# A change to a kernel

A Trainium2 kernel in raw Bass. Each change is traced through the code before it is run; then its result is given, and at the end why.

## The inputs

From the reference program:

~~~python
D_MODEL = 1024
BATCH = 1
SEQ = 512
DEPTH = 2
N_MIXERS = 2
EXPAND = 2
D_INNER = EXPAND * D_MODEL
HEAD_SIZE = 64
N_HEADS = D_INNER // HEAD_SIZE
LORA_DECAY = 64
LORA_A = 64
LORA_V = 32
N_LERP = 6
CONV_WIDTH = 3
N_RWKV = (DEPTH + 1) // 2
N_CONV = DEPTH // 2
RMS_EPS = 1e-6
GN_EPS = 64e-5
L2_EPS = 1e-12
DEPTH_2 = 1
CHUNK = 64
Q_BLOCK = 128
MIX = D_MODEL
W_LRU = MIX // 2
LRU_BLOCKS = 8
LRU_BW = W_LRU // LRU_BLOCKS
LRU_C = 8.0
CONV_A = 4
SB_HEADS = 4
SB_DH = MIX // 4 // SB_HEADS
SB_W = SB_HEADS * SB_DH
DF_HEADS = 4
DF_DV = MIX // 4 // DF_HEADS
DF_DQK = DF_DV // 2
DF_W = DF_HEADS * DF_DV
D_FF = ((8 * D_MODEL // 3 + 255) // 256) * 256
CONV_FF = 3
EPS = 1e-6
IN_SIZES = [W_LRU, W_LRU, SB_W, SB_W, SB_W, DF_W, DF_W, DF_W]
P_IN = sum(IN_SIZES)
_drawn_inputs = setup_inputs
def setup_inputs(seed=0):
    out = dict(first_inputs(seed))
    for name, value in second_inputs(seed + 1).items():
        if name != "x":
            out[name + "_2"] = value
    return out
def setup_inputs(seed=0):
    import zlib
    import numpy as np
    out = dict(_drawn_inputs(seed))
    spreads = {}
    factors = {'a_w1': 3.423,
     'a_w2': 3.43,
     'a_lnw': 3.863,
     'a_lnb': 3.524,
     'norm1_g_2': 3.2,
     'conv_a_b_2': 8.134,
     'b_rgate_2': 34.947,
     'b_igate_2': 32.836,
     'lam_k1_2': 8.0,
     'subln_g_2': 27.882,
     'norm2_g_2': 11.216,
     'conv_ff_b_2': 23.057,
     'final_g_2': 22.881}
    for name, (base, spread) in spreads.items():
        noise = np.random.default_rng([zlib.crc32(name.encode()), seed]).standard_normal(out[name].shape)
        drawn = base * np.exp(spread * noise) if base else spread * noise
        out[name] = __import__('jax').numpy.asarray(drawn.astype(out[name].dtype))
    for name, factor in factors.items():
        out[name] = (out[name] * factor).astype(out[name].dtype)
    return out
~~~

## The kernel

This version passes the check below. Parts that the changes do not touch are left out, as marked.

~~~python
from contextlib import ExitStack
import numpy as np
import concourse.bass as bass
from concourse import mybir
ALU = mybir.AluOpType
ACT = mybir.ActivationFunctionType
AX_X = mybir.AxisListType.X
F32 = mybir.dt.float32
F32R = mybir.dt.float32r
P = 128
T = 512
D = 1024
# ... lines 13 to 15 left out
HD = 64
NCH = T // HD
TB = T // P
# ... lines 19 to 24 left out
FC = DFF // P
# ... lines 26 to 37 left out
          ("subln_g_2", P),
          ("norm2_g_2", D), ("conv_ff_w_2", 6 * DFF), ("conv_ff_b_2", 2 * DFF), ("final_g_2", D)]
PCOL = {}
_at = 0
for _name, _len in PARAMS:
    PCOL[_name] = _at
    _at += _len // P
NPAR = _at
CONSTS = [("ident", P), ("head_sum", P), ("head_mean", P), ("row_mean", P), ("center", P), ("score_mask", 2 * HD),
          ("level_first", HD), ("level_mask", 5 * HD), ("scan_keep", T), ("eye", HD),
          ("minus_after", P), ("minus_all", P), ("before", P)]
CCOL = {}
_at = 0
for _name, _len in CONSTS:
    CCOL[_name] = _at
    _at += _len
NCON = _at
def constants():
    c = np.zeros((P, NCON), np.float32)
    i, j = np.meshgrid(np.arange(P), np.arange(P), indexing="ij")
    same = (i // HD) == (j // HD)
    def put(name, a):
        c[:, CCOL[name]:CCOL[name] + a.shape[1]] = a
    put("ident", i == j)
    put("head_sum", same)
    put("head_mean", same / HD)
    put("row_mean", np.full((P, P), 1.0 / D))
    put("center", 1.0 * (i == j) - same / HD)
# ... lines 66 to 72 stand in the diff
    put("minus_after", -1.0 * (i > j))
    put("minus_all", -np.ones((P, P)))
    put("before", i < j)
    return c
def distances():
    d = np.zeros((P, DIST[-1]), np.float32)
    for b in range(TB):
        t, s = np.meshgrid(b * P + np.arange(P), np.arange((b + 1) * P), indexing="ij")
        d[:, DIST[b]:DIST[b + 1]] = np.where(s // HD <= t // HD, np.abs(t - s), FAR)
    return d
def need(eng, sem, n):
    if isinstance(n, int) and n <= 0:
        return
    eng.wait_ge(sem, n)
def apart(eng):
    eng.nop(nofuse=True)
class Sems:
    def __init__(self, nc, ctx, phase):
        self.nc, self.ctx, self.phase, self.have = nc, ctx, phase, {}
        ctx.callback(self.clear)
    def __call__(self, name):
        if name not in self.have:
            self.have[name] = self.ctx.enter_context(self.nc.semaphore(f"{self.phase}_{name}"))
        return self.have[name]
    def clear(self):
        numbers = sorted(s.num for s in self.have.values())
        first = 0
        for n in range(1, len(numbers) + 1):
# ... lines 101 to 113 left out
def norm_factor(act, S, tag, bank, rstd, eps):
    act.activation(rstd, bank, ACT.Ln, bias=eps).then_inc(S(tag + "_ln"), 1)
    act.wait_ge(S(tag + "_ln"), 1)
    act.activation(rstd, rstd, ACT.Exp, scale=-0.5).then_inc(S(tag + "_rstd"), 1)
def program(nc, ins, out):
    with ExitStack() as top:
        def sbt(ctx, name, shape, dt=F32, side="left"):
            return ctx.enter_context(nc.sbuf_tensor(name, shape, dt, side=side))
        def pair(ctx, name, chunks, side="left"):
            return [sbt(ctx, name + part, [P, chunks, T], F32R, side) for part in ("_hi", "_lo")]
        psum = top.enter_context(nc.psum_tensor("bank", [P, 8, T], F32))
        bank = [psum[:, i, :] for i in range(8)]
# ... lines 126 to 129 left out
        C = {n: con[:, CCOL[n]:CCOL[n] + k] for n, k in CONSTS}
        V = {n: par[:, PCOL[n]:PCOL[n] + k // P] for n, k in PARAMS}
        K = dict(con_at=con_at, nc=nc, ins=ins, out=out, bank=bank, psum=psum, C=C, V=V, eps=eps, con=con, par=par, sbt=sbt, pair=pair)
        with ExitStack() as right:
# ... lines 134 to 143 left out
            with ExitStack() as left:
                K["lerp"] = {n: pair(left, f"lerp_{n}", DC) for n in "kv"}
                K["r_all"] = nc.dram_tensor("r_all", (IC, P, T), F32).ap()
# ... lines 147 to 150 left out
def lerp_phase(K):
    nc, ins, bank, C, V = (K[n] for n in ("nc", "ins", "bank", "C", "V"))
# ... lines 153 to 155 left out
    with ExitStack() as ctx:
        S = Sems(nc, ctx, "lerp")
# ... lines 158 to 224 left out
        def _(act):
# ... lines 226 to 232 left out
            def split(n):
                act.wait_ge(S(f"w{n % RING}"), 16 * (n // RING) + 16)
                need(act, S("g_mm"), n - RING + 1)
                act.activation(w_hi[:, n % RING, :], raw[:, n % RING, :], ACT.Copy).then_inc(S("whi"), 1)
            def hi(e):
# ... lines 238 to 241 left out
                act.activation(pairs[name][0][:, j, :], full[:, e % 2, :], ACT.Copy).then_inc(S("lerp_hi"), 1)
            def kept(n, j):
# ... lines 244 to 249 left out
                act.activation(to, h[:, j, :], ACT.Copy, scale=rest[:, n, j:j + 1]).then_inc(S("own" if n == 0 else "own_w"), 1)
# ... lines 251 to 264 left out
            for n in range(N):
# ... lines 266 to 274 left out
                if n == 6:
                    act.wait_ge(S("hid_mm"), 2)
                    act.activation(hidden[LORA:P, :], bank[1][LORA:P, :], ACT.Copy).then_inc(S("hid"), 1)
                if n < IC:
                    need(act, S("gate"), n - 1)
                    act.activation(thg[:, n % 2, :], bank[2 + n % JOBS][:, :], ACT.Tanh, scale=0.5).then_inc(S("thg"), 1)
# ... lines 281 to 283 left out
                else:
# ... lines 285 to 289 left out
                    act.activation(thg[:, c % 2, :], bank[2 + n % JOBS][:, :], ACT.Copy).then_inc(S("r_out"), 1)
# ... lines 291 to 294 left out
        def _(pe):
            pe.wait_ge(S("row_mean"), 16)
            pe.wait_ge(S("norm_sum"), DC - 1)
            pe.matmul(bank[0][:, :], C["row_mean"], total, start=True, stop=True).then_inc(S("norm_mean"), 1)
# ... lines 299 to 426 left out
def rwkv_phase(K):
    nc, ins, bank, psum, C, V = (K[n] for n in ("nc", "ins", "bank", "psum", "C", "V"))
# ... lines 429 to 431 left out
    with ExitStack() as ctx:
        S = Sems(nc, ctx, "mix")
# ... lines 434 to 453 left out
        LA = sbt(ctx, "LA", [P, 2, TB, 2, HD])
        MK = sbt(ctx, "MK", [P, 2, TB, 2, HD])
        XK = sbt(ctx, "XK", [P, TB, 2, P])
        NTG = sbt(ctx, "NTG", [P, TB, 2, P])
        tok = {n: sbt(ctx, f"{n}_tok", [P, TB, P]) for n in ("kd", "be", "v")}
        inv, low, invT = (sbt(ctx, n, [P, 2, TB, HD]) for n in ("inv", "low", "invT"))
        swapT = sbt(ctx, "swapT", [P, TB, HD])
        rh, rh_at = placed("rh")
        phi = sbt(ctx, "phi", [P, NCH, HD])
        st = sbt(ctx, "st", [P, NCH, HD])
        yc = sbt(ctx, "yc", [P, T])
        yv, yv_at = placed("yv")
        halves = {"nsq": (nn, over_("nn_hi", cum_at, T), over_("nn_lo", nn_at, T)),
                  "ysq": (yv, over_("yv_hi", rh_at, T), over_("yv_lo", yv_at, T)),
                  "bon": (kraw, over_("bon_hi", vT_at, T), over_("bon_lo", kraw_at, T))}
        sums_at = K["con_at"] + 4 * CCOL["head_sum"]
        head_sum, head_mean = (over_("exact_" + n, sums_at + 4 * P * k, P) for k, n in enumerate(("sum", "mean")))
        K["head_mean"] = head_mean
        chan = lambda n, i: mixpar[:, n, i:i + 1]
        block = ctx.enter_context(nc.Block())
        GK, GV = bank[0:2]
        half = T // 2
        YS = [bank[2 + j][:, 0:half] for j in range(2)]
        STATE = [bank[3 - j][:, half:T] for j in range(2)]
        ROT = bank[4:6]
        X = bank[6:8]
        chunks = lambda ap: ap.rearrange("p (n t) -> p n t", t=HD)
        over = lambda ap, n: ap.rearrange("p (o k) -> p o k", o=1).broadcast_to([ap.shape[0], n, ap.shape[1]])
        pairs = lambda ap: ap.rearrange("p (b t) -> p b t", t=2 * HD)
# ... lines 483 to 488 stand in the diff
        def run(step):
            def loop(eng):
                for c in range(IC):
                    step(c)
            return loop
        def cols(n):
            return slice(n * HD, (n + 1) * HD)
        def more(c):
            return not (isinstance(c, int) and c >= IC - 2)
        @block.sync
        def _(sp):
            def load(c, p=None):
                need(sp, S("wlo_k"), c)
                sp.dma_start(raw["k"][:, :], ins["w_k"][c]).then_inc(S("w_k"), 16)
                need(sp, S("lora_mm"), 2 * c)
                sp.dma_start(lora[:, :], ins["lora2"][c]).then_inc(S("w_lora"), 16)
                need(sp, S("wlo_v"), 2 * c)
                sp.dma_start(raw["v"][:, :], ins["w_v"][c]).then_inc(S("w_v"), 16)
                need(sp, S("rt"), c)
                need(sp, S("bon"), c)
                sp.dma_start(rraw[:, :], K["r_all"][c]).then_inc(S("r_in"), 16)
            load(0)
            load(1)
            with sp.Fori(2, IC) as c:
                load(c)
            sp.wait_ge(S("k_mm"), IC)
            for g in range(LOADED):
# ... lines 516 to 518 left out
        def _(pool):
            def halved(sem, n):
                whole, hi, lo = halves[sem]
                pool.wait_ge(S(sem), n + 1)
                apart(pool)
                pool.tensor_scalar(hi[:, :], whole[:, :], 1.0, 0.0, ALU.mult, ALU.add).then_inc(S(sem + "_hi"), 1)
                pool.wait_ge(S(sem + "_hi"), n + 1)
                apart(pool)
# ... lines 527 to 541 left out
            def prepare(n, p):
                pool.wait_ge(S("tanh_w"), n + 1)
                apart(pool)
# ... lines 545 to 549 left out
                apart(pool)
                pool.tensor_scalar(kp[:, :], tha[:, :], chan(n, 2), chan(n, 3), ALU.mult, ALU.add)\
                    .then_inc(S("kfac"), 1)
            def rate(n):
                pool.wait_ge(S("kfac"), n + 1)
                apart(pool)
                pool.tensor_scalar(tha[:, :], tha[:, :], 0.5, 0.5, ALU.mult, ALU.add).then_inc(S("a"), 1)
            def chunk_ends(n, p):
                pool.wait_ge(S("exp"), 2 * n + 1)
                need(pool, S("st"), 7 * (n - 1))
                apart(pool)
                pool.tensor_scalar(ends[:, p, :].rearrange("p (n t) -> p n t", t=1), decays[:, :, HD:HD + 1], 1.0, 0.0,
                                   ALU.mult, ALU.add).then_inc(S("ends"), 1)
            def key_weights(n):
                pool.wait_ge(S("w_k"), 16 * n + 16)
                pool.wait_ge(S("k_mm"), n)
                pool.tensor_scalar(wts["k"][0][:, :], raw["k"][:, :], 1.0, 0.0, ALU.mult, ALU.add)\
                    .then_inc(S("whi_k"), 1)
            def finished(c, p):
                pool.wait_ge(S("yrs"), c + 1)
                apart(pool)
                pool.tensor_tensor(yc[:, :], yc[:, :], yv[:, :], ALU.mult).then_inc(S("yn"), 1)
                pool.wait_ge(S("yn"), c + 1)
                apart(pool)
                pool.tensor_scalar(yc[:, :], yc[:, :], chan(c, 6), chan(c, 7), ALU.mult, ALU.add).then_inc(S("affine"), 1)
                pool.wait_ge(S("affine"), c + 1)
                pool.wait_ge(S("bonus"), c + 1)
                apart(pool)
                pool.tensor_tensor(yc[:, :], yc[:, :], bonus[:, p, :], ALU.add).then_inc(S("plus"), 1)
# ... lines 579 to 587 stand in the diff
                if last:
                    pool.wait_ge(S("inv0"), 2 * IC)
                    out_halves(range(10))
                if c > 0:
                    halved("ysq", c - 1)
                if not last:
                    rate(c + 1)
                if more(c):
                    key_weights(c + 2)
                if not last:
                    read_halves(c + 1)
                    chunk_ends(c + 1, 1 - q)
                    if c > 0:
                        finished(c - 1, 1 - q)
            pool.memset(decays[:, :, 0:1], 1.0).then_inc(S("ones"), 1)
            key_halves(0)
            prepare(0, 0)
            rate(0)
            read_halves(0)
            chunk_ends(0, 0)
            run(step)(pool)
            out_halves(range(10, IC - 1))
            halved("ysq", IC - 1)
        @block.scalar
        def _(act):
            def tanh_decay(n, q):
                act.wait_ge(S("lora_mm"), 2 * n + 1)
                need(act, S("cum"), n)
                act.activation(ld[:, :], GV[:, :], ACT.Tanh, bias=chan(n, 0), scale=0.5).then_inc(S("tanh_w"), 1)
            def tanh_rate(n, q):
                act.wait_ge(S("lora_mm"), 2 * n + 2)
                need(act, S("bet"), n)
                act.activation(tha[:, :], GK[:, :], ACT.Tanh, bias=chan(n, 1), scale=0.5)\
                    .then_inc(S("tanh_a"), 1)
            def exps(n):
# ... lines 623 to 628 left out
                act.activation(cum[:, :], cum[:, :], ACT.Exp, scale=-1.0).then_inc(S("exp"), 1)
            def keys(n, q):
                act.wait_ge(S("k_mm"), n + 1)
                need(act, S("kap"), n)
                act.activation(kk[:, :], GK[:, :], ACT.Copy, scale=chan(n, 4)).then_inc(S("kk0"), 1)
                need(act, S("kp"), n)
                need(act, S("bsum_mm"), n)
                act.activation(kraw[:, :], GK[:, :], ACT.Copy).then_inc(S("kraw"), 1)
# ... lines 637 to 639 left out
            def values(n):
                act.wait_ge(S("v_mm"), n + 1)
                need(act, S("bonus"), n)
                need(act, S("turn_mm"), 4 * (n - 1) + 2)
                act.activation(vT[:, :], GV[:, :], ACT.Copy).then_inc(S("vT"), 1)
            def split(n, name):
                act.wait_ge(S("w_" + name), 16 * n + 16)
                need(act, S(name + "_mm"), n)
                act.activation(wts[name][0][:, :], raw[name][:, :], ACT.Copy).then_inc(S("whi_" + name), 1)
            def key_log(n):
                act.wait_ge(S("nclamp"), n + 1)
                act.activation(nn[:, :], nn[:, :], ACT.Ln, scale=float(2 ** 20)).then_inc(S("nln"), 1)
            def key_root(n):
                act.wait_ge(S("nln"), n + 1)
                act.activation(nn[:, :], nn[:, :], ACT.Exp, scale=-0.5, bias=eps[:, 2:3]).then_inc(S("nrs"), 1)
            def output_log(c):
                act.wait_ge(S("var_mm"), c + 1)
                act.activation(yv[:, :], ROT[0][:, :], ACT.Ln, bias=eps[:, 1:2]).then_inc(S("yln"), 1)
            def output_root(c):
                act.wait_ge(S("yln"), c + 1)
                act.activation(yv[:, :], yv[:, :], ACT.Exp, scale=-0.5).then_inc(S("yrs"), 1)
            def turned(c, k):
                act.wait_ge(S("turn_mm"), 4 * c + k + 1)
                if k == 0:
                    src = ROT[0][:, :].rearrange("p (b h k) -> p b h k", h=2, k=HD)
                    for j in range(2):
                        act.activation(XK[rows[1 - j], :, 1, 0:HD], src[rows[j], :, 1, :], ACT.Copy, scale=-1.0)
                    act.activation(XK[:, :, 0, 0:HD], src[:, :, 0, :], ACT.Copy, scale=-1.0).then_inc(S("turned"), 1)
                else:
# ... lines 669 to 674 stand in the diff
                elif lv < LV:
                    act.wait_ge(S("up"), (LV - 1) * c + lv)
                else:
                    act.wait_ge(S("inv"), inv_count(c, LV))
                for j in range(2):
                    act.activation(swapT[rows[1 - j], :, :], invT[rows[j], 1, :, :], ACT.Copy).then_inc(S("swap"), 1)
            def outputs(c):
                act.wait_ge(S("y_mm"), c + 1)
                need(act, S("gated"), c)
                y_banks = psum[:, 2:4, 0:half].rearrange("p j (b t) -> p b j t", t=HD)
                act.activation(parity(yc[:, :]), y_banks, ACT.Copy).then_inc(S("y"), 1)
                act.activation(parity(yv[:, :]), y_banks, ACT.Square).then_inc(S("ysq"), 1)
            def out_split(g):
                act.wait_ge(D(f"w{g % RAW}"), 16 * (g // RAW) + 16)
                need(act, D("used"), g - RING + 1)
                act.activation(out_hi[:, g % RING, :], out_raw[:, g % RAW, :], ACT.Copy).then_inc(D("whi"), 1)
            def y_whole(*ks):
                for k in ks:
                    act.wait_ge(S("gated"), k + 1)
                    act.activation(y[0][:, k, :], gate[:, k, :], ACT.Copy).then_inc(D("y1_hi"), 1)
            def step(c, p=None):
                last = isinstance(c, int) and c == IC - 1
                first = isinstance(c, int) and c == 0
# ... lines 698 to 703 stand in the diff
                turned(c, 0)
                swapped(c, 1)
                swapped(c, 2)
                turned(c, 1)
                if not last:
                    keys(c + 1, 1 - q)
                else:
                    out_split(2)
                swapped(c, 3)
                turned(c, 2)
                if not last:
                    tanh_decay(c + 1, 1 - q)
                    tanh_rate(c + 1, 1 - q)
                turned(c, 3)
                if last:
                    out_split(3)
                if not first:
                    outputs(c - 1)
                swapped(c, 4)
                act.wait_ge(S("mv_mm"), c + 1)
                for h, from_ in enumerate((ROT[1], GV)):
                    act.activation(XK[:, :, h, HD:P], thin(from_[:, 0:half]), ACT.Copy).then_inc(S("mv"), 1)
                act.preload_act_table_set("natural_log")
                if not last:
                    key_log(c + 1)
                swapped(c, LV)
                if not first:
# ... lines 731 to 734 left out
                for h in range(2):
                    act.activation(NTG[:, :, h, :], X[h][:, :].rearrange("p (b t) -> p b t", t=P), ACT.Copy)\
# ... lines 737 to 755 left out
            for n, exact in (("head_sum", head_sum), ("head_mean", head_mean)):
                act.activation(exact[:, :], C[n], ACT.Copy).then_inc(S("exact"), 1)
            split(0, "k")
            split(0, "v")
            keys(0, 0)
# ... lines 761 to 774 left out
        def _(pe):
# ... lines 776 to 811 left out
                over_heads("ysq", c, ROT[0], head_mean).then_inc(S("var_mm"), 1)
            def key_sums(n):
                pe.wait_ge(S("tanh_a"), n + 1)
                over_heads("nsq", n, GK, head_sum).then_inc(S("nn_mm"), 1)
            def bonus_sums(n):
                pe.wait_ge(S("nclamp"), n + 1)
                over_heads("bon", n, GK, head_sum).then_inc(S("bsum_mm"), 1)
            def scores(lhs, out, q):
                for b in range(TB):
                    for k, src in enumerate((kap[:, :], rt[:, q, :])):
                        for h in range(2):
                            for j in range(2):
                                tk = cols(2 * b + j)
                                m = pe.matmul(out[h][rows[j], cols(2 * b + k)], lhs[rows[h], tk], src[rows[h], tk],
                                              start=True, stop=True)
                return m
            def turn(c, k):
                if k < 2:
                    pe.wait_ge(S("mk"), 2 * c + k + 1)
                else:
                    pe.wait_ge(S("turned"), 4 * c + k - 1)
                src = (kap, vT, bet, kd)[k]
                for b in range(TB):
                    tk = slice(b * P, (b + 1) * P)
                    if k == 1:
                        m = pe.matmul(ROT[k % 2][:, tk], src[:, tk], C["center"], start=True, stop=True)
                    else:
                        m = pe.transpose(ROT[k % 2][:, tk], src[:, tk], C["ident"])
# ... lines 840 to 845 stand in the diff
                        for j in range(2):
                            m = pe.matmul(X[h][rows[j ^ h], cols(b)], LA[rows[j], h, b, 0, :], inv[rows[j], h, b, :],
                                          start=True, stop=True)
                m.then_inc(S("low_mm"), 1)
            def up_products(c, lv):
                pe.wait_ge(S("low"), LV * c + lv + 1)
                pe.wait_ge(S("swap"), 2 * ((LV + 1) * c + lv + 1))
                apart(pe)
                for b in range(TB):
                    for h in range(2):
                        for j in range(2):
                            right = invT[rows[j], 0, b, :] if h == 0 else swapT[rows[1 - j], b, :]
                            m = pe.matmul(X[h][rows[j], cols(TB + b)], low[rows[j ^ h], h, b, :], right,
                                          start=True, stop=True)
                m.then_inc(S("up_mm"), 1)
            def mixed_values(c):
                if c < IC - 1:
                    pe.wait_ge(S("tanh_w"), c + 2)
                else:
                    pe.wait_ge(S("vT"), c + 1)
                pe.wait_ge(S("turned"), 4 * c + 4)
                apart(pe)
                for b in range(TB):
                    for h in range(2):
                        for j in range(2):
                            m = pe.matmul((ROT[1], GV)[h][rows[j ^ h], cols(b)], MK[rows[j], h, b, 0, :],
                                          tok["v"][rows[j], b, rows[h]], start=True, stop=True)
                m.then_inc(S("mv_mm"), 1)
            def chain(c, i):
                b, j = divmod(i, 2)
                pe.wait_ge(S("st"), 7 * c + i)
                apart(pe)
# ... lines 878 to 882 left out
                if i == 1:
                    pe.wait_ge(S("rh"), c + 1)
                    apart(pe)
# ... lines 886 to 916 left out
                        yield from projected(0, k, whole=False)
                for k in range(IC - 2):
                    yield from projected(1, k)
                for k in (IC - 2, IC - 1):
                    for n in range(2):
                        yield from projected(n, k)
            project = projection()
            def step(c, p=None):
                q = c % 2 if p is None else p
                last = isinstance(c, int) and c == IC - 1
                first = isinstance(c, int) and c == 0
                keys = iter(()) if last else dense(c + 1, "k", GK)
                values = iter(()) if last else dense(c + 1, "v", GV)
                def fill(some, k, late=0):
                    for _ in range(late if last else k):
                        next(project if last else some, None)
                def states(i):
                    if not first:
                        chain(c - 1, i)
                pe.wait_ge(S("bet"), c + 1)
                pe.wait_ge(S("kap"), c + 1)
                pe.wait_ge(S("rt"), c + 1)
                need(pe, S("tkg"), 2 * c)
                apart(pe)
                scores(bet, X, q).then_inc(S("la_mm"), 1)
                pe.wait_ge(S("kd"), c + 1)
                need(pe, S("phi"), 2 * c)
# ... lines 944 to 967 stand in the diff
                if not last:
                    low_rank(c + 1)
                else:
                    fill(keys, 0, 3)
                low_products(c, 3)
                states(7)
                turn(c, 3)
                fill(keys, 0, 3)
                up_products(c, 3)
                if not last:
                    key_sums(c + 1)
                else:
                    fill(keys, 0, 3)
                mixed_values(c)
                low_products(c, 4)
                need(pe, S("ysq"), c)
                apart(pe)
                for i in range(NCH):
                    b, j = divmod(i, 2)
                    for h in range(2):
                        pe.matmul(YS[j][rows[h], cols(b)], tok["v"][rows[j], b, rows[h]], MK[rows[j], h, b, 1, :],
                                  start=(b == 0), stop=False, skip_group_check=True)
                fill(values, 2)
                up_products(c, 4)
                fill(keys, 0, 3)
                if not first:
                    variances(c - 1)
                fill(values, 6, 3)
                pe.wait_ge(S("mv"), 2 * c + 2)
                pe.wait_ge(S("inv"), inv_count(c, LV))
                pe.wait_ge(S("swap"), 2 * (LV + 1) * (c + 1))
                apart(pe)
                for b in range(TB):
                    for h in range(2):
                        for j in range(2):
                            left = invT[rows[j], 0, b, :] if h == 0 else swapT[rows[1 - j], b, :]
                            m = pe.matmul(X[h][rows[j], b * P:(b + 1) * P], left, XK[rows[j ^ h], b, h, :],
                                          start=True, stop=True)
# ... lines 1006 to 1011 stand in the diff
                for i in range(1, NCH - 1):
                    b, j = divmod(i, 2)
                    for h in range(2):
                        pe.matmul(ROT[j][rows[h], cols(TB + b)], NTG[rows[j], b, h, 0:HD],
                                  tok["be"][rows[j], b, rows[h]], start=True, stop=True)
                for i in range(NCH):
                    b, j = divmod(i, 2)
                    for h in range(2):
                        m = pe.matmul(ROT[j][rows[h], cols(b)], NTG[rows[j], b, h, 0:HD], LA[rows[j], h, b, 1, :],
                                      start=True, stop=True)
                m.then_inc(S("phi_mm"), 1)
                for i in range(NCH):
                    b, j = divmod(i, 2)
                    for h in range(2):
                        m = pe.matmul(YS[j][rows[h], cols(b)], NTG[rows[j], b, h, HD:P], LA[rows[j], h, b, 1, :],
                                      start=False, stop=False, skip_group_check=True)
                m.then_inc(S("y_own"), 1)
                if not last:
                    bonus_sums(c + 1)
                fill(values, 24, 3)
                pe.wait_ge(S("y_own"), c + 1)
                apart(pe)
                for i in range(NCH - 1):
                    b, j = divmod(i, 2)
                    for h in range(2):
                        pe.matmul(STATE[j][rows[h], cols(b)], tok["kd"][rows[j], b, rows[h]],
                                  tok["v"][rows[j], b, rows[h]], start=False, stop=False, skip_group_check=True)
# ... lines 1039 to 1057 left out
        def _(dve):
            def decay(n):
                dve.wait_ge(S("ld"), n + 1)
                need(dve, S("bet"), n)
                dve.tensor_tensor_scan(cum[:, :], C["scan_keep"], ld[:, :], 0.0, ALU.mult, ALU.add)\
# ... lines 1063 to 1123 left out
            def masked(dst, src, sem):
                dve.tensor_tensor(dst.rearrange("p b k t -> p b (k t)"), pairs(src), over(C["score_mask"], TB),
                                  ALU.mult).then_inc(S(sem), 1)
# ... lines 1127 to 1131 left out
            both = lambda t: t.rearrange("p h b k -> p (h b) k")
            def out_split(g, parts=(0, 1)):
                dve.wait_ge(D("whi"), g + 1)
                if g == 2:
                    dve.wait_ge(S("v_mm"), IC)
                at = slice(parts[0] * DC * P // 2, (parts[-1] + 1) * DC * P // 2)
                low = split_lo(dve, out_lo[:, g % RING, at], out_raw[:, g % RAW, at], out_hi[:, g % RING, at])
                if 1 in parts:
                    low.then_inc(D("wlo"), 1)
            def step(c, p=None):
                q = c % 2 if p is None else p
                last = isinstance(c, int) and c == IC - 1
                first = isinstance(c, int) and c == 0
                def states(i):
                    if not first:
                        state(c - 1, 1 - q, i)
                def masked_low(lv):
                    dve.wait_ge(S("low_mm"), LV * c + lv + 1)
                    dve.tensor_tensor(low[:, :, :, :], heads(0), over2(C["level_mask"][:, lv * HD:(lv + 1) * HD]),
                                      ALU.mult).then_inc(S("low"), 1)
                def added(lv):
                    dve.wait_ge(S("up_mm"), LV * c + lv + 1)
                    up = dve.tensor_tensor(invT[:, :, :, :], invT[:, :, :, :], heads(half), ALU.add)
                    if lv < LV - 1:
                        up.then_inc(S("up"), 1)
                        dve.wait_ge(S("up"), (LV - 1) * c + lv + 1)
                        dve.transpose(both(inv[:, :, :, :]), both(invT[:, :, :, :])).then_inc(S("inv"), 1)
# ... lines 1159 to 1169 stand in the diff
                dve.wait_ge(S("inv0"), 2 * c + 2)
                dve.transpose(both(inv[:, :, :, :]), both(invT[:, :, :, :])).then_inc(S("inv"), 1)
                dve.wait_ge(S("mk_mm"), c + 1)
                masked(MK[:, 0], ROT[0][:, :], "mk")
                masked_low(0)
                states(2)
                masked(MK[:, 1], ROT[1][:, :], "mk")
                if last:
                    out_split(1, (0,))
                added(0)
                states(3)
                masked_low(1)
                states(4)
                if not last:
                    split(c + 1, "v", 0, 2)
                else:
                    out_split(1, (1,))
                added(1)
                states(5)
                masked_low(2)
                states(6)
                if not last:
                    split(c + 1, "v", 1, 2)
                else:
                    out_split(2, (0,))
                added(2)
                states(7)
# ... lines 1197 to 1219 left out
                for j in range(2):
                    at = slice(2, 7, 2) if j == 0 else slice(1, 6, 2)
                    dve.tensor_tensor(phi[:, at, :], thin(ROT[j][:, half:T])[:, 1 - j:4 - j, :], over(C["eye"], 3),
                                      ALU.add).then_inc(S("phi"), 1)
                dve.tensor_tensor(parity(rh[:, :]), psum[:, 4:6, 0:half].rearrange("p j (b t) -> p b j t", t=HD),
# ... lines 1225 to 1258 left out
def inv_count(c, lv):
    return LVL * c + lv + 1
def dense_phase(K):
    nc, ins, out, bank, psum, C, V, sbt, gate, eps = (K[n] for n in ("nc", "ins", "out", "bank", "psum", "C", "V",
# ... lines 1263 to 1266 left out
    SB_SCALE, DF_SCALE = 64 ** -0.5, 32 ** -0.5
# ... lines 1268 to 1309 left out
    with ExitStack() as ctx:
        S = K["dense"]
# ... lines 1312 to 1315 left out
        def over(name, at, chunk, chunks, dt=F32R):
            return nc.alloc_sbuf_tensor_at(name, [P, chunks, T], dt, offset=at + 4 * T * chunk)
# ... lines 1318 to 1334 left out
        h = [over("h_hi", zone_at, 0, DC), over("h_lo", zone_at, DC, DC)]
# ... lines 1336 to 1341 left out
        zs = psum[:, 2:5, :].rearrange("p b t -> p (b t)")[:, 0:ZN]
# ... lines 1343 to 1351 left out
        m_hi = [over("m_hi_a", room_at, 28, 4), over("m_hi_b", gate_at, DC + TB, 4)]
        m_lo = over("m_lo", gate_at, 0, DC)
        m = lambda k: (m_hi[k // 4][:, k % 4, :], m_lo[:, ORDER[k], :])
        z, uu, uth, ufull = room[:, 28:30, :], room[:, 30:32, :], room[:, 32, :], room[:, 33, :]
        parts = [(over(f"ff_{n}", a, 0, IC), over(f"ff_{n}_end", room_at, c, FC - IC))
# ... lines 1357 to 1401 left out
        def _(pe):
# ... lines 1403 to 1425 left out
            def totals(tag):
                for name, at in SUMS[tag]:
                    pe.wait_ge(S(f"{tag}_sum_{name}"), DC - 1)
                    pe.matmul(bank[at][:, :], C["row_mean"], sq[name][:, 0, :], start=True, stop=True)\
# ... lines 1430 to 1440 left out
            def token_factors():
                pe.wait_ge(S("rr"), 1)
                for b in range(TB):
                    t = pe.matmul(bank[6][:, b:b + 1], rs[:, 1, b * P:(b + 1) * P], C["ident"][:, 0:1], start=True,
# ... lines 1445 to 1500 left out
            def attention():
                steps = between()
                def fill(n, s_):
                    for _ in range(STEPS[n][s_]):
                        next(steps)
# ... lines 1506 to 1514 left out
                for n in range(4):
                    hp, op = rows[n % 2], rows[1 - n % 2]
                    fill(n, 0)
                    if n == 2:
                        pe.wait_ge(S("copied"), evacuated(ITEMS.index(("q", 15))))
                    for b in range(TB):
# ... lines 1521 to 1529 left out
                        fill(n, 1 + b)
                    pe.wait_ge(S("spm"), 2 * n + 2)
                    for i in range(TB - 1, -1, -1):
                        at = ZAT[i]
                        t = pe.matmul(zs[:, at:at + N(i)], C["minus_after"], sp_[:, at:at + N(i)], start=True,
                                      stop=(i == TB - 1), skip_group_check=True)
                        for j in range(i + 1, TB):
                            t = pe.matmul(zs[:, at + (j - i) * P:at + N(i)], C["minus_all"],
# ... lines 1538 to 1540 left out
                    fill(n, 5)
                    pe.wait_ge(S("dscore"), 4 * n + 4)
                    for b in range(TB):
# ... lines 1544 to 1546 left out
                        for j in range(b + 1):
                            t = pe.transpose(bank[b % 2][:, j * P:(j + 1) * P],
                                             pr[:, 0, DIST[b] + j * P:DIST[b] + (j + 1) * P], C["ident"])
                        t.then_inc(S("pT_mm"), 1)
                    fill(n, 6)
# ... lines 1552 to 1561 left out
                    fill(n, 7)
# ... lines 1563 to 1570 left out
                    fill(n, 8)
# ... lines 1572 to 1574 left out
                    fill(n, 9)
# ... lines 1576 to 1593 left out
        def _(act):
            def split(g):
# ... lines 1596 to 1600 left out
                act.activation(w_hi[:, g % RING, 0:width], raw[:, g % RAW, 0:width], ACT.Copy).then_inc(S("whi"), 1)
            def out_stage(tag, step, extra_work=None):
                for n in range(DC):
# ... lines 1604 to 1607 left out
                    if gain:
                        act.activation(h[0][:, n, :], x[:, n, :], ACT.Copy, scale=gains(gain, n))\
                            .then_inc(S(f"h{step}_hi"), 1)
                    for name, _ in SUMS[tag]:
                        if n > 1:
                            act.wait_ge(S(f"{tag}_sum_{name}"), n - 1)
                        scale = V["final_norm"][:, n:n + 1] if name == "next" else 1.0
                        act.activation(sq[name][:, min(n, 1), :], x[:, n, :], ACT.Square, scale=scale)\
# ... lines 1616 to 1623 left out
            def conv_stage():
                for n in range(IC):
                    g = AT["conv"] + 4 * n + RING
                    split(g)
                    if n == 0:
                        factor("out1", "plain", 0)
                        act.activation(rs[:, 1, :], rs[:, 0, :], ACT.Exp, scale=-1.0).then_inc(S("out1_rvar"), 1)
                        act.wait_ge(S("out1_rvar"), 1)
                        act.activation(rs[:, 0, :], rs[:, 0, :], ACT.Exp, scale=-0.5).then_inc(S("out1_rstd"), 1)
# ... lines 1633 to 1635 left out
                    act.activation(cv, cu, ACT.Copy, scale=V["b_conv"][:, 2 * IC + n:2 * IC + n + 1])\
# ... lines 1637 to 1642 left out
                    act.activation(th, sg, ACT.Tanh, scale=0.5).then_inc(S("th"), 1)
                    split(g + 3)
                keep(IC - 1)
            def keep(n):
                act.wait_ge(S("full"), n + 1)
                act.activation(y[0][:, n, :], full, ACT.Copy).then_inc(S("y2_hi"), 1)
            def small_parameters():
                act.activation(lp[:, 0, :], V["lru_lambda_2"], ACT.Abs).then_inc(S("sp_abs"), 1)
                act.wait_ge(S("sp_abs"), 1)
                act.activation(lp[:, 1, :], lp[:, 0, :], ACT.Exp, scale=-1.0).then_inc(S("sp_e"), 1)
# ... lines 1653 to 1656 left out
            def lru(n, part):
                if part == 0:
                    act.wait_ge(S("copied"), evacuated(ITEMS.index(("y", n))))
                    need(act, S("ix"), n)
                    act.activation(xc, xy[:, n % 2, :], ACT.Identity, bias=V["conv_a_b_2"][:, n:n + 1],
                                   scale=V["conv_a_w_2"][:, 12 + n:13 + n]).then_inc(S("xc0"), 1)
                    need(act, S("lru_out"), n)
                    act.activation(gl, xy[:, 2 + n % 2, :], ACT.Square).then_inc(S("ysq"), 1)
                elif part == 1:
                    t = turn_of(ITEMS.index(("g", n)))
                    for g, dst in enumerate((rr, ii)):
                        act.wait_ge(S("rg_mm"), 2 * n + g + 1)
                        act.activation(dst, bank[BANK[(t + g) % 2]][:, :], ACT.Tanh, bias=lp[:, 8 + g, n:n + 1],
                                       scale=0.5).then_inc(S("gate"), 1)
                    act.wait_ge(S("yin"), n + 1)
                    act.activation(gl, gl, ACT.Tanh, scale=GELU).then_inc(S("yth"), 1)
                    act.wait_ge(S("la"), n + 1)
# ... lines 1674 to 1677 left out
                    act.activation(g2, g1, ACT.Ln, bias=one[:, 0:1], scale=-1.0).then_inc(S("ln2"), 1)
                    act.activation(g1, g1, ACT.Ln, bias=tiny[:, 0:1], scale=-2.0).then_inc(S("ln1"), 1)
                elif part == 3:
                    act.wait_ge(S("lndiff"), n + 1)
                    act.activation(g1, g1, ACT.Exp, scale=0.5).then_inc(S("gam"), 1)
            def in_stage():
                for k in range(4):
                    split(AT["in2"] + k + RING)
                    if k == 0:
                        factor("out2", "plain", 0)
                        act.activation(rs[:, 1, :], rs[:, 0, :], ACT.Exp, scale=-1.0).then_inc(S("out2_rvar"), 1)
                        act.wait_ge(S("out2_rvar"), 1)
                        act.activation(rs[:, 0, :], rs[:, 0, :], ACT.Exp, scale=-0.5).then_inc(S("out2_rstd"), 1)
# ... lines 1691 to 1693 left out
                        act.activation(rs[:, 1, :], rs[:, 1, :], ACT.Exp, scale=-0.5).then_inc(S("out2_rstd2"), 1)
            def whole(k):
                if k == 0:
                    act.wait_ge(S("lru_out"), LRUCH)
                act.activation(m(k)[0], mixed[:, ORDER[k], :], ACT.Copy).then_inc(S("m_hi"), 1)
# ... lines 1699 to 1719 left out
            def attention():
# ... lines 1721 to 1727 left out
                for n in range(4):
                    hp, op = rows[n % 2], rows[1 - n % 2]
                    act.wait_ge(S("zabs"), n + 1)
                    act.activation(za, za, ACT.Exp, scale=-1.0).then_inc(S("sb_e"), 1)
# ... lines 1732 to 1734 left out
                    for b in range(TB):
                        act.wait_ge(S("dmax"), 4 * n + b + 1)
                        for m_ in range(2):
                            act.activation(pr[:, m_, DIST[b]:DIST[b + 1]], pr[:, m_, DIST[b]:DIST[b + 1]], ACT.Exp,
                                           bias=ds_[:, 0, m_, b:b + 1], scale=DF_SCALE,
# ... lines 1740 to 1744 left out
                    for b in range(TB):
                        act.wait_ge(S("pT_mm"), 4 * n + b + 1)
                        need(act, S("do_mm"), n)
                        act.activation(pT[:, DIST[b]:DIST[b + 1]], bank[b % 2][:, 0:(b + 1) * P], ACT.Copy)\
# ... lines 1749 to 1753 left out
                    act.activation(mixed[hp, 4 + n // 2, :], bank[6][hp, :], ACT.Copy).then_inc(S("sb_out"), 1)
# ... lines 1755 to 1757 left out
                    act.activation(do[hp, :], bank[6][op, :], ACT.Copy).then_inc(S("do"), 1)
                    behind(n, 8)
                    if n % 2:
# ... lines 1761 to 1765 left out
                        act.activation(dsq, dsq, ACT.Exp, scale=-0.5).then_inc(S("drs"), 1)
# ... lines 1767 to 1771 left out
            def up_stage():
                for n in range(FC):
                    g = AT["up"] + 2 * n + RING
                    for q in range(2):
                        split(g + q)
                        if n == q == 0:
                            factor("out3", "plain", 0)
                            act.activation(rs[:, 0, :], rs[:, 0, :], ACT.Exp, scale=-0.5).then_inc(S("out3_rstd"), 1)
# ... lines 1780 to 1782 left out
                        act.activation(uu[:, q, :], z[:, q, :], ACT.Identity, bias=V["conv_ff_b_2"][:, at:at + 1],
                                       scale=V["conv_ff_w_2"][:, 4 * FC + at:4 * FC + at + 1]).then_inc(S("u0"), 1)
                        if q == 0:
                            act.wait_ge(S("tap1"), 2 * n + 1)
                            act.activation(uth, uu[:, 0, :], ACT.Tanh, scale=0.5).then_inc(S("uth"), 1)
                    act.wait_ge(S("ff"), n + 1)
                    act.activation(ff[0](n), ufull, ACT.Copy).then_inc(S("ff_hi"), 1)
# ... lines 1790 to 1798 left out
            act.activation(rs[:, 0, :], rs[:, 0, :], ACT.Exp, scale=-0.5).then_inc(S("down_rstd"), 1)
        @block.vector
        def _(dve):
# ... lines 1802 to 1922 left out
            def lru(n, part):
# ... lines 1924 to 1933 left out
                elif part == 1:
                    dve.wait_ge(S("gate"), 2 * n + 1)
                    dve.tensor_scalar(rr, rr, m4[:, n:n + 1], m4[:, n:n + 1], ALU.mult, ALU.add)\
                        .then_inc(S("la"), 1)
# ... lines 1938 to 1962 left out
            def channels(k, from_):
                scale = SB_SCALE if k in (8, 9) else 1.0
                dve.scalar_tensor_tensor(out=proj[:, k - 8, :], in0=from_[:, :], scalar=scale, in1=rs[:, 1, :],
# ... lines 1966 to 2028 left out
            def attention():
                for n in range(4):
                    behind(n, 0)
                    for b in range(TB):
# ... lines 2033 to 2038 left out
                        dve.scalar_tensor_tensor(out=some, in0=far, scalar=-SLOPE[n] / DF_SCALE,
                                                 in1=psum[:, 0:2, 0:(b + 1) * P], op0=ALU.mult, op1=ALU.add)\
# ... lines 2041 to 2084 left out
            def diagonal(t, done):
                mask = C["before"].rearrange("p (o t) -> p o t", o=1).broadcast_to([P, 2, P])
# ... lines 2087 to 2164 left out
def kernel(**inputs):
# ... lines 2166 to 2169 left out
    ins = {n: nc.dram_tensor(f"in_{n}", a.shape, F32, kind="ExternalInput").ap() for n, a in arrays.items()}
# ... lines 2171 to 2175 left out
~~~

## The check

Each version is built for the chip and then run in the instruction-level simulator with its race detector on. The run must end, and the outputs must be finite and agree with the reference within bounds. A version can fail by a data race, a semaphore race, a deadlock, NaN or inf, wrong values, a read of memory that it has not written, or a refusal by the build. The simulator fills memory that was never written with NaN and refuses most reads of bytes that still belong to an earlier tile.

## Change 1, to the kernel above

~~~diff
--- before.py
+++ after.py
@@ -66,7 +66,7 @@
     twice = lambda a: np.tile(a[0:HD, 0:HD], (2, 1))
     put("score_mask", np.concatenate([-1.0 * twice(j > i), 1.0 * twice(j >= i)], 1))
     below = lambda n: (i // (2 * n) == j // (2 * n)) & (i % (2 * n) >= n) & (j % (2 * n) < n)
-    put("level_first", twice(below(1).T))
+    put("level_first", -1.0 * twice(below(1).T))
     put("level_mask", np.concatenate([twice(below(1 << k)) for k in range(1, LVL)], 1))
     put("scan_keep", np.tile((np.arange(T) % HD != 0), (P, 1)))
     put("eye", twice(i == j))
@@ -483,6 +483,7 @@
         thin = lambda ap: ap.rearrange("p (b t) -> p b t", t=HD)
         parity = lambda ap: ap.rearrange("p (b j t) -> p b j t", j=2, t=HD)
         rows = (slice(0, HD), slice(HD, P))
+        scored = lambda k: psum[:, 6:8, :].rearrange("p h (b k t) -> p h b k t", k=2, t=HD)[:, :, :, k, :]
         heads = lambda at: psum[:, 6:8, at:at + half].rearrange("p h (b t) -> p h b t", t=HD)
         over2 = lambda ap: ap.rearrange("p (o q k) -> p o q k", o=1, q=1).broadcast_to([P, 2, TB, HD])
         LV = 5
@@ -579,9 +580,16 @@
                 pool.wait_ge(S("plus"), c + 1)
                 apart(pool)
                 pool.tensor_tensor(gate[:, c, :], gate[:, c, :], yc[:, :], ALU.mult).then_inc(S("gated"), 1)
+            def reads_masked(c):
+                pool.wait_ge(S("la"), 2 * c + 2)
+                pool.wait_ge(S("inv0"), 2 * c + 2)
+                apart(pool)
+                pool.tensor_tensor(LA[:, :, :, 1, :], LA[:, :, :, 1, :], over2(C["score_mask"][:, HD:2 * HD]), ALU.mult)\
+                    .then_inc(S("la_reads"), 1)
             def step(c, p=None):
                 q = c % 2 if p is None else p
                 last = c == IC - 1
+                reads_masked(c)
                 if not last:
                     key_halves(c + 1)
                     prepare(c + 1, 1 - q)
@@ -669,6 +677,10 @@
                     act.activation(tok[("v", "be", "kd")[k - 1]][:, :, :],
                                    ROT[k % 2][:, :].rearrange("p (b t) -> p b t", t=P), ACT.Copy)\
                         .then_inc(S("turned"), 1)
+            def chunk_matrix(c):
+                act.wait_ge(S("inv0"), 2 * c + 1)
+                for k in range(2):
+                    act.activation(LA[:, :, :, k, :], scored(k), ACT.Copy, scale=2.0 * k - 1.0).then_inc(S("la"), 1)
             def swapped(c, lv):
                 if lv == 0:
                     act.wait_ge(S("inv0"), 2 * c + 2)
@@ -698,6 +710,7 @@
                 q = c % 2 if p is None else p
                 if last:
                     y_whole(5, 6, 7)
+                chunk_matrix(c)
                 swapped(c, 0)
                 if last:
                     y_whole(8, 9, 10, 11, 12, 13)
@@ -840,6 +853,8 @@
                 m.then_inc(S("turn_mm"), 1)
             def low_products(c, lv):
                 pe.wait_ge(S("inv"), inv_count(c, lv))
+                if lv == 0:
+                    pe.wait_ge(S("la"), 2 * c + 2)
                 apart(pe)
                 for b in range(TB):
                     for h in range(2):
@@ -944,24 +959,24 @@
                 need(pe, S("rh"), c)
                 apart(pe)
                 scores(kd, ROT, q).then_inc(S("mk_mm"), 1)
-                fill(keys, 11, 10)
+                fill(keys, 6, 10)
                 low_products(c, 0)
                 states(1)
-                fill(keys, 3, 3)
+                fill(keys, 4, 3)
                 up_products(c, 0)
                 states(2)
                 turn(c, 0)
-                fill(keys, 3, 3)
+                fill(keys, 4, 3)
                 low_products(c, 1)
                 states(3)
-                fill(keys, 3, 3)
+                fill(keys, 4, 3)
                 up_products(c, 1)
                 states(4)
                 turn(c, 1)
-                fill(keys, 1, 3)
+                fill(keys, 2, 3)
                 low_products(c, 2)
                 states(5)
-                fill(keys, 3, 3)
+                fill(keys, 4, 3)
                 up_products(c, 2)
                 states(6)
                 turn(c, 2)
@@ -1006,6 +1021,7 @@
                 m.then_inc(S("tkg_mm"), 1)
                 fill(values, 8, 9)
                 pe.wait_ge(S("tkg"), 2 * c + 2)
+                pe.wait_ge(S("la_reads"), c + 1)
                 if not first:
                     pe.wait_ge(S("yln"), c)
                 apart(pe)
@@ -1159,11 +1175,7 @@
                     else:
                         up.then_inc(S("inv"), 1)
                 dve.wait_ge(S("la_mm"), c + 1)
-                for h in range(2):
-                    masked(LA[:, h], X[h][:, :], "la")
-                dve.wait_ge(S("la"), 2 * c + 2)
-                dve.tensor_tensor(both(invT[:, :, :, :]), LA[:, :, :, 0, :].rearrange("p h b k -> p (h b) k"),
-                                  over(C["level_first"], 2 * TB), ALU.mult).then_inc(S("inv0"), 1)
+                dve.tensor_tensor(invT[:, :, :, :], scored(0), over2(C["level_first"]), ALU.mult).then_inc(S("inv0"), 1)
                 dve.wait_ge(S("inv0"), 2 * c + 1)
                 dve.tensor_tensor(both(invT[:, :, :, :]), both(invT[:, :, :, :]), over(C["eye"], 2 * TB), ALU.add)\
                     .then_inc(S("inv0"), 1)
~~~

### Trace

1. Hunks in order.
 - Constants: `level_first` gains a factor -1.
 - `scored(k)`: view of PSUM banks 6 and 7, columns split as (b k t), result [P,2,4,64].
 - Pool: `reads_masked(c)` multiplies `LA[:, :, :, 1, :]` by the second half of `score_mask`, raises the new semaphore `la_reads`, and runs first in each step.
 - ACT: `chunk_matrix(c)` copies banks 6 and 7 into LA, scales -1 and +1, raising `la` twice; it is placed before `swapped(c, 0)`.
 - PE: `low_products` waits for `la` at level 0; fill counts change.
 - PE: `la_reads` wait before the products that follow `tkg`.
 - DVE: the two masked LA writes and their wait go; invT is made straight from PSUM.

2. Layout. `scores` writes `out[h][rows[j], cols(2 * b + k)]`, so b=0,k=1 lies at columns 64..127 and b=3,k=1 at 448..511. The view (b k t) with k=2, t=64 gives column 128b+64k+t: 64 and 448 for those two. LA is [P,2,4,2,64], so its k slice is [P,2,4,64]. Shapes and positions agree.

3. Sign. Formerly LA0 was X times -1 where j>i, and invT was LA0 times `level_first`. `below(1).T` is true only for even i with j=i+1, which lies inside j>i. X times -level_first is the same value. LA0 is copied with 2*0-1 = -1, LA1 with 2*1-1 = +1. The signs match.

4. LA0 is no longer masked: does junk on or below the diagonal reach a result? Its printed reader is `low_products`: out[t,m] = sum over s of LA0[s,t]*inv[s,m]. At level 0 inv has blocks of 2 (identity plus first level), and `level_mask` starts at `below(2)`. A kept entry has t in the lower half of a block of 4 and m in the upper half; inv[s,m] is nonzero only for s in m's block of 2, so s<t. At level 4 the blocks are 32, and t in 32..63 meets s in 0..31. Only strictly causal entries enter with nonzero weight; the others meet exact zeros or are masked afterwards by `masked_low`. The block transpose on VectorE is 32x32, and blocks up to 32 stay on its diagonal. Could junk become inf and give NaN under the mask? The raw scores were already multiplied by a zero mask in the passing code, so they were finite; the new sums combine them with inverse entries inside small blocks. The exact decay bound is in lines left out, but nothing printed points to overflow.

5. LA1 needs its mask before the `LA[rows[j], h, b, 1, :]` reads for phi_mm and y_own. Pool waits `la` >= 2c+2 (2 at c=0, 16 at c=7, 32 at c=15), multiplies, and raises `la_reads` to c+1. PE waits `la_reads` >= c+1 after the tkg wait and before both readers. The mask columns HD:2HD hold 1.0 where j>=i, the half formerly applied for k=1. The `exact_` tensors overlay only head_sum and head_mean, so score_mask is intact.

6. Do ACT and DVE meet in banks 6 and 7? ACT waits `inv0` >= 2c+1, which DVE's PSUM read raises on completion. DVE's next ops (add, transpose) are in SBUF, and its mk masks read banks 4 and 5. Its next X access, `masked_low(0)`, waits `low_mm`, which PE raises only after `la` >= 2c+2. The PSUM collision rule of the Trainium skill is by bank and quadrant; here every switch of engine on these banks has a wait.

7. Does PE overwrite X before ACT is done? The first writer after scores is `low_products(c, 0)`; it now waits 2c+2 as well as inv. Both increments are on ACT copies, and the full value is required. No write precedes them: turn, kd scores and keys use other banks.

8. Is LA overwritten while the previous step reads it? ACT at c is behind inv0 2c+1, behind `la_mm` c+1, behind PE's y_own matmuls of c-1. The TensorE page says matmuls complete in program order. Pool's multiply of c-1 finished before those matmuls through `la_reads` >= c. So the old readers and Pool are both ordered. Within step c Pool touches only k=1 while low_products reads k=0: disjoint 64-column runs.

9. invT reuse: PE waited for `swap` 2*(LV+1)*c in step c-1, covering ACT's last read, and its own reads precede la_mm. DVE's new first write stays behind la_mm; the removed `la` wait served only the LA read on DVE that is also gone. The next op still waits inv0 2c+1.

10. Cycle? Pool at the head of step c needs ACT's chunk_matrix(c), which needs DVE's first op, which needs PE scores, which need bet, kap and rt at c+1. Pool's parts, `key_halves(c)`, `prepare(c)`, `rate(c)` and `read_halves(c)`, run in step c-1 or the prologue. ACT formerly waited at that point for inv0 2c+2, later than the new wait of 2c+1. Pool's inv0 2c+2 needs only the DVE add. At c=15 `y_whole(5, 6, 7)` needs gated 8, long met. No ring forms.

11. Fill: old 11+3+3+3+1+3 = 24; new 6+4+4+4+2+4 = 24. Both end before `up_products(c, 2)`. ACT's `keys(c+1)` waits k_mm after swapped(c,2), and up_products 2 needs swap only for levels 0..2, so nothing depends backwards. The late counts are unchanged.

12. Legality. Pool's operands are all SBUF float32; the skill forbids it PSUM. Each has three free dimensions at most, as in `masked_low`. ACT reading PSUM into SBUF over two banks has the form of `outputs`. The DVE op has one PSUM input. `la` and `la_reads` have one producer engine each, and inv0's two increments are serialized by DVE's wait.

13. Weighing: the riskiest new access is ACT's read of banks 6 and 7 between DVE's read and PE's next write; `act.wait_ge(S("inv0"), 2 * c + 1)` and `pe.wait_ge(S("la"), 2 * c + 2)` close it. The in-place Pool mask is closed by `la_reads`. The forecast is that the version passes.

Verdict before the run: it passes the check (chance of passing: 86 in 100).

### Result

The version passed the check. It also gave the right result on a Trainium2 chip.

## Why change 1 passed

A near version deadlocked:

~~~text
DeadlockException: Deadlock detected!
simulate(): machine quiescent with 8 timeline(s) still parked — deadlock:
  The program has branches, so an instruction said to be still to come may never run.
  Core 0: ACT is stuck at I-2769 (EventSemaphore, just before kernel.py:641): mix_k_mm (Sem146) is 1 and must be >= 2. Everything found on this core that adds to it has run; PE I-4047 (Matmult, kernel.py:805) is the last in program order.
  Core 0: SP is stuck at I-23605 (FusedRegOps, just before kernel.py:505): mix_lora_mm (Sem139) is 2 and must be >= 4. PE I-4317 (Matmult, kernel.py:815) would add 1, but comes 1 instruction after I-4316, where PE is stuck; 29 more instructions would add to it.
[cut]
~~~

From that version to this one:

~~~diff
--- before.py
+++ after.py
@@ -977,5 +977,5 @@
                 low_products(c, 2)
                 states(5)
-                fill(keys, 3, 3)
+                fill(keys, 4, 3)
                 up_products(c, 2)
                 states(6)
~~~

One place where this rewrite can break is the redistribution of the key matmuls. In a step that is not the last, `fill(keys, ...)` advances `dense(c + 1, "k", GK)`. The later calls `fill(keys, 0, 3)` advance it by 0, so the six earlier calls must drain it.

The old counts are 11+3+3+3+1+3 = 24, and the new ones 6+4+4+4+2+4 = 24. The near version has `fill(keys, 3, 3)` before `up_products(c, 2)`, which gives 23. Its message has ACT waiting for `mix_k_mm` to reach 2 while it stays at 1, with every increment found already run. That fits `act.wait_ge(S("k_mm"), n + 1)` in `keys(1, ...)`: one advance is missing, and the matmul that raises `k_mm` is likely behind it. PE is parked at I-4316, likely in `low_rank` waiting on ACT's progress, so SP waits too. `fill(keys, 4, 3)` restores the last advance. The rule comes from the code and the message.

The new LA path is ordered as well. ACT copies banks 6 and 7 after `act.wait_ge(S("inv0"), 2 * c + 1)`, PE overwrites them after `pe.wait_ge(S("la"), 2 * c + 2)`, and the masked reads half is used after `pe.wait_ge(S("la_reads"), c + 1)`.

The trace in hindsight. The forecast was right. Step 11 covers the point on which the near version fails, with both sums recounted at 24; steps 5 to 8 close the new LA and PSUM accesses. Step 11 never shows that 24 is what `dense` needs, since its body is left out; it rests on equality with the passing sum, and the near run shows that 23 is too few. Step 4 left the decay bound open for the unmasked entries; the passing run settles it for these inputs. Step 13 names the PSUM read as the riskiest place, while the near version failed on the fill total.

To carry over. When matmul work handed out by a generator is spread anew over a step, add up the advances made on the non-last path and check that they still reach the instruction whose increment another engine awaits in that step.
